# A change to a kernel

A Trainium2 kernel in Tile for eight cores. Each change is traced through the code before it is run; then its result is given, and at the end why.

## The inputs

From the reference program:

~~~python
D_MODEL = 1024
BATCH = 1
SEQ = 2048
DEPTH = 1
CTX_LEN = 256
GRID_W = 64
W_LRU = D_MODEL // 2
W_POOL = D_MODEL // 4
W_CONF = D_MODEL // 4
W_MIX = W_LRU + W_POOL + W_CONF
LRU_HEADS = 8
LRU_HD = W_LRU // LRU_HEADS
LRU_CONV = 4
LRU_C = 8.0
POOL_WINDOWS = (2, 4, 8, 16)
POOL_GROUPS = len(POOL_WINDOWS)
POOL_GD = W_POOL // POOL_GROUPS
CONF_K = 31
IN_WIDTHS = (W_LRU, W_LRU, W_POOL, W_POOL, W_CONF, W_CONF, W_CONF)
N_IN = sum(IN_WIDTHS)
IN_SPLITS = tuple(int(v) for v in np.cumsum(IN_WIDTHS)[:-1])
EPS = 1e-6
LN_EPS = 1e-5
kernel_name = "hybrid_lru_pool_conformer_dit"
~~~

## The kernel

This version passes the check below. Parts that the changes do not touch are left out, as marked.

~~~python
import numpy as np
import concourse.bass as bass
import concourse.tile as tile
from concourse import mybir
from concourse.libnrt import (
    PhysicalAddress,
    get_dma_mask_from_physical,
    logical_to_physical_core_id,
)
BF = mybir.dt.bfloat16
F32 = mybir.dt.float32
ACT = mybir.ActivationFunctionType
# ... lines 13 to 17 left out
def _pos_table():
    def enc(p):
        omega = 1.0 / (10000.0 ** (np.arange(256, dtype=np.float32) / np.float32(256)))
        ang = p[:, None].astype(np.float32) * omega[None, :].astype(np.float32)
        return np.concatenate([np.sin(ang), np.cos(ang)], axis=-1)
    row = np.repeat(np.arange(32), 64)
    col = np.tile(np.arange(64), 32)
    return np.concatenate([enc(row), enc(col)], axis=-1).astype(np.float32)
def _pos_halo_table():
    pos = _pos_table()
    t = np.zeros((8, 128, 1024), np.float32)
    for pid in range(8):
        left = ((pid + 7) % 8) * 256 + 240
        right = ((pid + 1) % 8) * 256
        t[pid, 0:16] = pos[left : left + 16]
        t[pid, 64:80] = pos[right : right + 16]
    return t
# ... lines 35 to 43 stand in the diff
    for pid in range(8):
        t[pid, :, 0] = 0.0 if pid == 0 else 1.0
        t[pid, :, 1] = 0.0 if pid == 7 else 1.0
        mA = np.ones((8, 2, 8), np.float32)
        nA = np.zeros((8, 2, 8), np.float32)
        mH = np.ones((8, 2, 8), np.float32)
        for u in range(8):
            if u < 4:
                mA[u, 0, 0] = 0.0
                for r in range(8):
                    if r >= pid:
# ... lines 55 to 63 left out
        for pt in range(2):
            for half in range(2):
                w = (2, 4, 8, 16)[2 * pt + half]
                ps = slice(64 * half, 64 * half + 64)
                for e in range(2):
                    for i in range(8):
                        tl = i if e == 0 else 248 + i
                        tg = pid * 256 + tl
                        cnt = min(tg + w // 2, 2048) - max(tg - w // 2, 0)
                        t[pid, ps, 386 + pt * 16 + e * 8 + i] = w / cnt
    return t
def kernel(tc, ins, outs):
# ... lines 76 to 78 left out
    from contextlib import ExitStack
    bf = ml_dtypes.bfloat16
    pos_d = nc.inline_tensor(_pos_table().astype(bf), name="pos_tab")
# ... lines 82 to 92 stand in the diff
            winv_np[64 * half : 64 * half + 64, pt] = 1.0 / (2, 4, 8, 16)[2 * pt + half]
    winv_d = nc.inline_tensor(winv_np, name="winv_tab")
    x, ctx = ins["x"], ins["ctx"]
    ET = mybir.EngineType
    with ExitStack() as es:
        sb = es.enter_context(tc.sbuf_pool(name="sb", bufs=1))
        wk = es.enter_context(tc.sbuf_pool(name="wk", bufs=2))
        pa_ = es.enter_context(tc.psum_pool(name="pa", bufs=4))
        pg_ = es.enter_context(tc.psum_pool(name="pg", bufs=4))
        es.enter_context(tc.manual_schedule(engines={ET.PE, ET.Activation, ET.DVE, ET.Pool, ET.SP}))
        def bank(pool, name, dt=F32):
            n = 512 if dt == F32 else 1024
            return pool.tile([128, n], dt, tag="a" if pool is pa_ else "g", name=name)
        rows_b = sb.tile([128, 128], BF, name="rows_b")
        rows_a = sb.tile([128, 128], BF, name="rows_a")
        nc.vector.memset(rows_b[:], 0.0)
        nc.vector.memset(rows_a[:], 0.0)
        xin = sb.tile([128, 3, 1024], BF, name="xin")
        pos = sb.tile([128, 3, 1024], BF, name="pos")
# ... lines 112 to 160 stand in the diff
        nc.vector.memset(plw[:], 0.0)
        w_in = sb.tile([128, 8, 2304], BF, tag="w_in", name="w_in")
        w_in_r = ins["w_in"][0].rearrange("(k p) n -> p k n", p=128)
        def load_w(c0, c1, k0=0, k1=8):
            nc.sync.dma_start(out=w_in[:, k0:k1, c0:c1], in_=w_in_r[:, k0:k1, c0:c1])
        load_w(0, 512, 0, 4)
        mexp = sb.tile([128, 3], F32, name="mexp")
        nc.vector.memset(mexp[:], -0.5)
        epst = sb.tile([128, 1], F32, name="epst")
        nc.vector.memset(epst[:], 1e-6)
        zeros = sb.tile([128, 256], BF, name="zeros")
        nc.vector.memset(zeros[:], 0.0)
        onef = sb.tile([128, 128], F32, name="onef")
        nc.vector.memset(onef[:], 1.0)
        oneb = sb.tile([128, 128], BF, name="oneb")
        nc.vector.memset(oneb[:], 1.0)
        mcol = sb.tile([128, 1], BF, name="mcol")
        nc.vector.memset(mcol[:], 1.0 / 256)
        cth = sb.tile([128, 2, 8], F32, name="cth")
        nc.scalar.activation(out=cth[:], in_=c_sb[:], func=ACT.Tanh, scale=0.5)
        csl = sb.tile([128, 2, 8], F32, name="csl")
        nc.vector.scalar_tensor_tensor(out=csl[:], in0=cth[:], scalar=1.0, in1=c_sb[:], op0=ALU.add, op1=ALU.mult)
# ... lines 183 to 195 stand in the diff
        def addpos(t):
            nc.vector.tensor_tensor(out=xp[:, t, :], in0=xin[:, t, :], in1=pos[:, t, :], op=ALU.add)
        def square(t):
            nc.scalar.activation(out=sq[:], in_=xp[:, t, :], func=ACT.Square, accum_out=ss[:, t : t + 1])
        def V(name, n, i=0):
            key, c0 = off[name]
            return vec[key][:, c0 + i : c0 + i + n]
        addpos(0)
# ... lines 204 to 209 stand in the diff
        every = sb.tile([128, 8, 6], F32, name="every")
# ... lines 211 to 231 stand in the diff
        xnorm(0)
        xnorm(1)
        rms(2, 3)
        nc.vector.tensor_copy(out=vec[1][:], in_=vps[1][:, 0:128])
        xnorm(2)
        load_w(0, 512, 4, 8)
        for wi, nm in ((0, "lru_wa"), (1, "lru_wx")):
            for h in range(2):
                nc.sync.dma_start(
# ... lines 241 to 249 stand in the diff
            nc.sync.dma_start(
# ... lines 251 to 260 stand in the diff
        nc.sync.dma_start(out=cpw[:], in_=ins["conf_pw"][0].rearrange("(k p) n -> p k n", p=128))
        w_out = sb.tile([128, 8, 1024], BF, name="w_out")
        w_out_r = ins["w_out"][0].rearrange("(k p) n -> p k n", p=128)
        nc.sync.dma_start(out=w_out[:, 4:8, :], in_=w_out_r[:, 4:8, :])
        nc.sync.dma_start(out=w_out[:, 0:4, :], in_=w_out_r[:, 0:4, :])
        lex = sb.tile([128, 8], F32, name="lex")
        nc.scalar.activation(out=lex[:], in_=nab[:], func=ACT.Exp)
        lln = sb.tile([128, 8], F32, name="lln")
# ... lines 269 to 287 stand in the diff
        nc.vector.tensor_tensor(out=modx[:], in0=ev[:, :, 0], in1=V("b_mod", 24), op=ALU.add)
        nc.vector.tensor_tensor(out=modc[:], in0=ev[:, 0:16, 1], in1=V("b_mod", 16), op=ALU.add)
        gsx = sb.tile([128, 8], F32, name="gsx")
# ... lines 291 to 316 stand in the diff
                nc.tensor.matmul(ps[:, 0 : hi - lo], lhsT=w_in[:, k, ct * 128 : ct * 128 + 128], rhs=hx[:, k, lo:hi], start=(k == 0), stop=(k == 7))
# ... lines 318 to 328 stand in the diff
            nc.scalar.copy(out=vs[:, 0:309], in_=ps[:, 0:309])
            vsl[j] = vs
        def conv(j):
            vs = vsl[j]
            cp = bank(pa_, "cp")
# ... lines 334 to 356 stand in the diff
                nc.scalar.activation(out=ti[:, d, :], in_=gi[:, 0:288], func=ACT.Tanh, bias=hb[:, 8 + u : 9 + u], scale=0.5)
                nc.gpsimd.tensor_scalar(out=y[:, d, :], in0=tr[:], scalar1=1.0, scalar2=sp2[:, u : u + 1], op0=ALU.add, op1=ALU.mult)
            tris[j] = (y, ti)
        def expo(j):
            y, _ = tris[j]
            nc.scalar.activation(out=aa[j][:], in_=y[:], func=ACT.Exp, scale=-2.0)
# ... lines 363 to 437 stand in the diff
            s4 = sb.tile([128, 288], F32, tag="s4", name="s4")
            nc.gpsimd.tensor_tensor(out=s4[:, 2:287], in0=s2[:, 1:286], in1=s2[:, 3:288], op=ALU.add)
            if t == 0:
                lohalf, hihalf = s2, s4
            else:
                s8 = sb.tile([128, 288], F32, name="s8")
                nc.gpsimd.tensor_tensor(out=s8[:, 4:285], in0=s4[:, 2:283], in1=s4[:, 6:287], op=ALU.add)
# ... lines 445 to 486 stand in the diff
                nc.vector.tensor_copy(out=pk[:, ai, :, d, :].rearrange("p k j -> p j k"), in_=src[:, d:8:2, sl])
        rx = sb.tile([128, 8, 32], F32, name="rx")
# ... lines 489 to 553 stand in the diff
            for h in range(2):
                ops[t, h] = bank(pa_, "ops")
                for m in (4, 5, 6, 7):
# ... lines 557 to 560 left out
        msk = lambda i: core[:, 2 + 128 * i : 130 + 128 * i].rearrange("p (u k r) -> p u k r", u=8, k=2)
        nc.vector.tensor_tensor(out=cA[:], in0=rxv[:, 0], in1=msk(0), op=ALU.mult)
        nc.vector.tensor_tensor(out=cA[:], in0=cA[:], in1=msk(1), op=ALU.add)
        nc.vector.tensor_tensor(out=cH[:], in0=rxv[:, 1], in1=msk(2), op=ALU.mult)
# ... lines 565 to 567 left out
        nc.vector.tensor_tensor_scan(out=hin[:, 0:64], data0=cAf[:, 0:64], data1=cHf[:, 0:64], initial=0.0, op0=ALU.mult, op1=ALU.add)
        nc.vector.tensor_tensor_scan(out=hin[:, 127:63:-1], data0=cAf[:, 127:63:-1], data1=cHf[:, 127:63:-1], initial=0.0, op0=ALU.mult, op1=ALU.add)
        for t in range(2):
            tsl = slice(t * 128, t * 128 + 128)
            zts = [wk.tile([128, 128], BF, name="zt%d" % j) for j in range(4)]
            for j in range(4):
                nc.vector.scalar_tensor_tensor(out=zts[j][:], in0=qq[:, 0, j, tsl], scalar=hin[:, j * 16 + 15 : j * 16 + 16], in1=z0[:, j, tsl], op0=ALU.mult, op1=ALU.add)
            for j in range(4):
                nc.vector.scalar_tensor_tensor(out=z[:, j, tsl], in0=qq[:, 1, j, tsl], scalar=hin[:, 64 + j * 16 : 65 + j * 16], in1=zts[j][:], op0=ALU.mult, op1=ALU.add)
# ... lines 577 to 584 stand in the diff
            for h in range(2):
                hsl = slice(h * 512, h * 512 + 512)
                nc.scalar.activation(out=sq[:, hsl], in_=ops[t, h][:], func=ACT.Square, accum_out=oss[:, t, h : h + 1])
                nc.vector.tensor_tensor(out=oG[:, hsl], in0=ops[t, h][:], in1=Gb[:, hsl], op=ALU.mult)
            nc.vector.tensor_tensor(out=om[:], in0=oss[:, t, 0:1], in1=oss[:, t, 1:2], op=ALU.add)
            ost = wk.tile([128, 1], F32, name="ost")
# ... lines 591 to 599 stand in the diff
                for arm in tc.SwitchCoreId([ET.Pool, ET.SP], n=512):
                    rank = arm.logical % 8
                    tgt = logical_to_physical_core_id(arm.logical - rank, arm.node_id_4, trn_type="TRN2")
                    pa = PhysicalAddress.from_phys(tgt)
                    if rank != 0:
                        mask = get_dma_mask_from_physical(int(arm) % 128, tgt)
                        cc.remote_dma(gat[:, rank * 2 + t, :], fin[t][:], remote_sem=cc.sems[t], pid=pa.pnc, routing_id=pa.rid, dma_engine_mask=mask)
                    else:
                        if t == 0:
                            cc.wait_entry_barrier(synchronizes=[gat[:]])
                        tot = 0
# ... lines 611 to 617 stand in the diff
~~~

## The check

Each version is built for the chip and then run in the instruction-level simulator with its race detector on. The run must end, and the outputs must be finite and agree with the reference within bounds. A version can fail by a data race, a semaphore race, a deadlock, NaN or inf, wrong values, a read of memory that it has not written, or a refusal by the build. The simulator fills memory that was never written with NaN and refuses most reads of bytes that still belong to an earlier tile. Tile gives a tile its slot at its first write; tiles of one tag take their slots in the order in which the code first writes them, while other ready work may be reordered; a deadlock over slots is found when the kernel is built. The race detector takes semaphore waits and drains, with what follows from them, as order. Queue order serves between TensorE's matmuls and transposes, except in the row-tile case below; on another engine it does not order a compute instruction's write after an earlier compute instruction's read, whatever the distance. It also counts as data races, when nothing orders them, two engines on one PSUM bank and 32-partition quadrant, reads included; two matmuls from different row tiles of one tiling mode into one bank and quadrant; and two Pool instructions in which different Q7 cores both read or both write the same 16 partitions, the cores being counted from each operand's start partition. A wait on an engine's compute instruction covers its earlier compute instructions. Most reads of SBUF or PSUM bytes last written under another tensor's name are refused, padding included.

## Change 1, to the kernel above

~~~diff
--- before.py
+++ after.py
@@ -35,9 +35,11 @@
 NMASK = 128
 NC_COLS = 2 + 3 * NMASK + 32
 def _edge_table():
-    t = np.ones((8, 128, 2), np.float32)
-    t[0, :, 0] = 0.0
-    t[7, :, 1] = 0.0
+    t = np.ones((8, 128, 67), np.float32)
+    t[0, :, 0:16] = 0.0
+    t[7, :, 16:32] = 0.0
+    t[0, :, 32:34] = 0.0
+    t[7, :, 66:67] = 0.0
     return t
 def _core_table():
     t = np.zeros((8, 128, NC_COLS), np.float32)
@@ -82,11 +84,12 @@
     posh_d = nc.inline_tensor(_pos_halo_table().astype(bf), name="posh_tab")
     edge_d = nc.inline_tensor(_edge_table(), name="edge_tab")
     core_d = nc.inline_tensor(_core_table(), name="core_tab")
-    id_d = nc.inline_tensor(np.eye(128, dtype=np.float32).astype(bf), name="ident_tab")
-    cen_np = np.zeros((128, 2, 128), np.float32)
-    cen_np[:, 0, :] = np.eye(128) - 1.0 / 256
-    cen_np[:, 1, :] = -1.0 / 256
-    cen_d = nc.inline_tensor(cen_np.astype(bf), name="center_tab")
+    con_np = np.zeros((128, 128 + 32 + 256), np.float32)
+    con_np[:, 0:128] = np.eye(128)
+    con_np[:, 128:160] = np.tile(np.eye(32), (4, 1))
+    con_np[:, 160:288] = np.eye(128) - 1.0 / 256
+    con_np[:, 288:416] = -1.0 / 256
+    con_d = nc.inline_tensor(con_np.astype(bf), name="const_tab")
     winv_np = np.zeros((128, 2), np.float32)
     for pt in range(2):
         for half in range(2):
@@ -112,49 +115,48 @@
         nc.vector.memset(xin[:, 2, :], 0.0)
         nc.vector.memset(pos[64:128, 2, :], 0.0)
         off = {}
-        def rows(eng, tile_, key, name, ap, n):
-            c0 = off.get(key, 0)
-            eng.dma_start(out=tile_[c0 : c0 + n, :], in_=ap)
+        def rows(key, name, ap, n):
+            c0 = off.get(key, 0 if key == 0 else 64)
+            nc.gpsimd.dma_start(out=(rows_b, rows_a)[key][c0 : c0 + n, :], in_=ap)
             off[name] = (key, c0)
             off[key] = c0 + n
-        def rb(eng, name, ap, n):
-            rows(eng, rows_b, 0, name, ap, n)
-        def ra(eng, name, ap, n):
-            rows(eng, rows_a, 1, name, ap, n)
         c_sb = sb.tile([128, 2, 8], BF, name="c_sb")
         nc.scalar.dma_start(out=c_sb[:, 0, :], in_=ins["c"][:, :].rearrange("o (p k) -> p (o k)", k=8))
         nc.scalar.dma_start(out=c_sb[:, 1, :], in_=ins["c_ctx"][:].rearrange("(p k) -> p k", k=8))
-        ident = sb.tile([128, 128], BF, name="ident")
-        nc.scalar.dma_start(out=ident[:], in_=id_d[:, :])
-        rb(nc.scalar, "b_mod", ins["b_mod"][0].rearrange("(r p) -> r p", p=128), 24)
-        rb(nc.scalar, "g_pre", ins["g_pre"][0].rearrange("(r p) -> r p", p=128), 8)
-        wmod = sb.tile([128, 8, 384], BF, tag="wmod", name="wmod")
-        nc.scalar.dma_start(out=wmod[:], in_=ins["w_mod"][0].rearrange("(p k) n -> p k n", k=8))
+        con = sb.tile([128, 416], BF, name="con")
+        nc.scalar.dma_start(out=con[:], in_=con_d[:, :])
+        ident = con[:, 0:128]
         pid = nc.sync.partition_id()
         r0 = pid * 256
         nc.sync.dma_start(out=xin[:, 0:2, :], in_=x[0, bass.ds(r0, 256), :].rearrange("(t p) d -> p t d", p=128))
         nc.sync.dma_start(out=pos[:, 0:2, :], in_=pos_d[bass.ds(r0, 256), :].rearrange("(t p) d -> p t d", p=128))
         prv = nc.s_assert_within((pid + 7) % 8, 0, 7)
         nxt = nc.s_assert_within((pid + 1) % 8, 0, 7)
-        nc.sync.dma_start(out=pos[0:80, 2, :], in_=posh_d[bass.ds(pid, 1), 0:80, :].rearrange("o p n -> p (o n)"))
         nc.sync.dma_start(out=xin[0:16, 2, :], in_=x[0, bass.ds(prv * 256 + 240, 16), :])
         nc.sync.dma_start(out=xin[64:80, 2, :], in_=x[0, bass.ds(nxt * 256, 16), :])
         nc.sync.dma_start(out=xin[82:114, 2, :], in_=ctx[0, bass.ds(pid * 32, 32), :])
+        nc.sync.dma_start(out=pos[0:80, 2, :], in_=posh_d[bass.ds(pid, 1), 0:80, :].rearrange("o p n -> p (o n)"))
         nc.sync.dma_start(out=xin[80:82, 2, :], in_=ctx[0, bass.ds(prv * 32 + 30, 2), :])
         nc.sync.dma_start(out=xin[114:115, 2, :], in_=ctx[0, bass.ds(nxt * 32, 1), :])
-        edge = sb.tile([128, 2], F32, name="edge")
+        wmod = sb.tile([128, 8, 384], BF, tag="wmod", name="wmod")
+        nc.scalar.dma_start(out=wmod[:], in_=ins["w_mod"][0].rearrange("(p k) n -> p k n", k=8))
+        edge = sb.tile([128, 67], F32, name="edge")
         nc.sync.dma_start(out=edge[:], in_=edge_d[bass.ds(pid, 1), :, :].rearrange("o p n -> p (o n)"))
-        rb(nc.gpsimd, "lam", ins["lru_lambda"][0].rearrange("d (r p) -> (d r) p", p=128), 8)
-        rb(nc.gpsimd, "conv_w", ins["lru_conv_w"][0].rearrange("t (r p) -> (t r) p", p=128), 16)
-        rb(nc.gpsimd, "conv_b", ins["lru_conv_b"][0].rearrange("(r p) -> r p", p=128), 4)
-        rb(nc.gpsimd, "ba", ins["lru_ba"][0].rearrange("d (r p) -> (d r) p", p=128), 8)
-        rb(nc.gpsimd, "bx", ins["lru_bx"][0].rearrange("d (r p) -> (d r) p", p=128), 8)
-        ra(nc.gpsimd, "dw", ins["conf_dw"][0].rearrange("t (r p) -> (t r) p", p=128), 62)
-        ra(nc.gpsimd, "pool_scale", ins["pool_scale"][0].rearrange("(r p) -> r p", p=128), 2)
-        ra(nc.gpsimd, "dw_b", ins["conf_dw_b"][0].rearrange("(r p) -> r p", p=128), 2)
-        ra(nc.gpsimd, "ln_g", ins["conf_ln_g"][0].rearrange("(r p) -> r p", p=128), 2)
-        ra(nc.gpsimd, "ln_b", ins["conf_ln_b"][0].rearrange("(r p) -> r p", p=128), 2)
-        ra(nc.gpsimd, "g_post", ins["g_post"][0].rearrange("(r p) -> r p", p=128), 8)
+        rows(0, "b_mod", ins["b_mod"][0].rearrange("(r p) -> r p", p=128), 24)
+        rows(0, "g_pre", ins["g_pre"][0].rearrange("(r p) -> r p", p=128), 8)
+        rows(0, "lam", ins["lru_lambda"][0].rearrange("d (r p) -> (d r) p", p=128), 8)
+        rows(0, "conv_w", ins["lru_conv_w"][0].rearrange("t (r p) -> (t r) p", p=128), 16)
+        rows(0, "conv_b", ins["lru_conv_b"][0].rearrange("(r p) -> r p", p=128), 4)
+        rows(0, "ba", ins["lru_ba"][0].rearrange("d (r p) -> (d r) p", p=128), 8)
+        rows(0, "bx", ins["lru_bx"][0].rearrange("d (r p) -> (d r) p", p=128), 8)
+        dwr = ins["conf_dw"][0]
+        nc.gpsimd.dma_start(out=rows_a[0:56, :].rearrange("r (s c) -> r s c", c=32), in_=dwr[0:28, :].rearrange("(m s) (g c) -> m g s c", s=4, c=32))
+        nc.gpsimd.dma_start(out=rows_a[56:64, 0:96].rearrange("r (s c) -> r s c", c=32), in_=dwr[28:31, :].rearrange("s (g c) -> g s c", c=32))
+        rows(1, "dw_b", ins["conf_dw_b"][0].rearrange("(r p) -> r p", p=128), 2)
+        rows(1, "ln_g", ins["conf_ln_g"][0].rearrange("(r p) -> r p", p=128), 2)
+        rows(1, "ln_b", ins["conf_ln_b"][0].rearrange("(r p) -> r p", p=128), 2)
+        rows(1, "pool_scale", ins["pool_scale"][0].rearrange("(r p) -> r p", p=128), 2)
+        rows(1, "g_post", ins["g_post"][0].rearrange("(r p) -> r p", p=128), 8)
         gw = sb.tile([128, 2, 2, 4, 128], BF, name="gw")
         nc.vector.memset(gw[:], 0.0)
         plw = sb.tile([128, 2, 128], BF, name="plw")
@@ -183,13 +185,13 @@
         cs = sb.tile([128, 8, 2], BF, name="cs")
         nc.vector.tensor_scalar(out=cs[:].rearrange("p k v -> p v k"), in0=csl[:], scalar1=0.5, scalar2=None, op0=ALU.mult)
         pm = bank(pa_, "pm")
+        vec = [sb.tile([128, 128], F32, name="vec%d" % i) for i in range(2)]
+        vps = [bank(pa_, "vps%d" % i, BF) for i in range(2)]
+        nc.tensor.transpose(vps[0][:, 0:128], rows_b[:], ident)
         for j in range(3):
             for k in range(8):
                 nc.tensor.matmul(pm[:, 2 * j : 2 * j + 2], lhsT=wmod[:, k, j * 128 : (j + 1) * 128], rhs=cs[:, k, :], start=(k == 0), stop=(k == 7))
-        vec = [sb.tile([128, 128], F32, name="vec%d" % i) for i in range(2)]
-        vps = [bank(pa_, "vps%d" % i, BF) for i in range(2)]
-        nc.tensor.transpose(vps[0][:, 0:128], rows_b[:], ident[:])
-        nc.tensor.transpose(vps[1][:, 0:128], rows_a[:], ident[:])
+        nc.tensor.transpose(vps[1][:, 0:128], rows_a[:], ident)
         xp = xin
         ss = sb.tile([128, 3], F32, name="ss")
         sq = sb.tile([128, 1024], BF, name="sq")
@@ -204,6 +206,19 @@
         square(0)
         addpos(1)
         square(1)
+        nc.vector.tensor_copy(out=vec[0][:], in_=vps[0][:, 0:128])
+        lab = sb.tile([128, 8], F32, name="lab")
+        nc.vector.tensor_scalar(out=lab[:], in0=V("lam", 8), scalar1=-1.0, scalar2=None, op0=ALU.mult)
+        nab = sb.tile([128, 8], F32, name="nab")
+        nc.vector.tensor_tensor(out=nab[:], in0=lab[:], in1=V("lam", 8), op=ALU.min)
+        hb = sb.tile([128, 16], F32, name="hb")
+        nc.vector.tensor_scalar(out=hb[:], in0=V("ba", 16), scalar1=0.5, scalar2=None, op0=ALU.mult)
+        ms = sb.tile([128, 3], F32, name="ms")
+        rstd = sb.tile([128, 3], F32, name="rstd")
+        def rms(lo, hi):
+            nc.vector.tensor_scalar(out=ms[:, lo:hi], in0=ss[:, lo:hi], scalar1=1.0 / 1024, scalar2=1e-6, op0=ALU.mult, op1=ALU.add)
+            nc.gpsimd.tensor_tensor(out=rstd[:, lo:hi], in0=ms[:, lo:hi], in1=mexp[:, lo:hi], op=ALU.pow)
+        rms(0, 2)
         mine = sb.tile([128, 6], F32, name="mine")
         nc.vector.tensor_copy(out=mine[:], in_=pm[:, 0:6])
         nc.vector.memset(w_in[:, 4, 0:2], 0.0)
@@ -211,21 +226,8 @@
         with tc.collective(replica_groups=GROUPS, shared_outs=[every[:]], sems=1) as cc:
             cc.remote_dma_broadcast_einops(every[:], mine[:], remote_sem=cc.sems[0], repeat="R p f -> S p R f")
             cc.wait_inc(cc.sems[0], 16, acquire=[every[:]])
-        ms = sb.tile([128, 3], F32, name="ms")
-        rstd = sb.tile([128, 3], F32, name="rstd")
-        def rms(lo, hi):
-            nc.vector.tensor_scalar(out=ms[:, lo:hi], in0=ss[:, lo:hi], scalar1=1.0 / 1024, scalar2=1e-6, op0=ALU.mult, op1=ALU.add)
-            nc.gpsimd.tensor_tensor(out=rstd[:, lo:hi], in0=ms[:, lo:hi], in1=mexp[:, lo:hi], op=ALU.pow)
-        nc.vector.tensor_copy(out=vec[0][:], in_=vps[0][:, 0:128])
-        rms(0, 2)
         addpos(2)
         square(2)
-        lab = sb.tile([128, 8], F32, name="lab")
-        nc.vector.tensor_scalar(out=lab[:], in0=V("lam", 8), scalar1=-1.0, scalar2=None, op0=ALU.mult)
-        nab = sb.tile([128, 8], F32, name="nab")
-        nc.vector.tensor_tensor(out=nab[:], in0=lab[:], in1=V("lam", 8), op=ALU.min)
-        hb = sb.tile([128, 16], F32, name="hb")
-        nc.vector.tensor_scalar(out=hb[:], in0=V("ba", 16), scalar1=0.5, scalar2=None, op0=ALU.mult)
         xn = pos
         def xnorm(t):
             nc.vector.tensor_scalar(out=xn[:, t, :], in0=xp[:, t, :], scalar1=rstd[:, t : t + 1], scalar2=None, op0=ALU.mult)
@@ -241,9 +243,11 @@
                     out=gw[64 * h : 64 * h + 64, wi, :, :, 64 * h : 64 * h + 64].rearrange("p d j o -> p (d j) o"),
                     in_=ins[nm][0].rearrange("d (j h) i o -> h i (d j) o", h=2)[h],
                 )
+        load_w(1024, 1280)
         load_w(1536, 2048)
-        load_w(1024, 1280)
         load_w(512, 1024)
+        core = sb.tile([128, NC_COLS], F32, name="core")
+        nc.sync.dma_start(out=core[:], in_=core_d[bass.ds(pid, 1), :, :].rearrange("o p n -> p (o n)"))
         load_w(1280, 1536)
         load_w(2048, 2304)
         for h in range(2):
@@ -251,10 +255,6 @@
                 out=plw[64 * h : 64 * h + 64, :, 64 * h : 64 * h + 64],
                 in_=ins["pool_w"][0].rearrange("(j h) i o -> h i j o", h=2)[h],
             )
-        core = sb.tile([128, NC_COLS], F32, name="core")
-        nc.sync.dma_start(out=core[:], in_=core_d[bass.ds(pid, 1), :, :].rearrange("o p n -> p (o n)"))
-        cenm = sb.tile([128, 2, 128], BF, name="cenm")
-        nc.sync.dma_start(out=cenm[:], in_=cen_d[:, :, :])
         winv = sb.tile([128, 2], F32, name="winv")
         nc.sync.dma_start(out=winv[:], in_=winv_d[:, :])
         cpw = sb.tile([128, 2, 256], BF, name="cpw")
@@ -269,19 +269,8 @@
         nc.scalar.activation(out=lln[:], in_=lex[:], func=ACT.Ln, bias=1.0)
         dum = sb.tile([128, 1], F32, name="dum")
         nc.scalar.activation(out=dum[:], in_=epst[:], func=ACT.Tanh)
-        diag = sb.tile([128, 16, 128], BF, name="diag")
-        cdiag = sb.tile([128, 62, 128], BF, name="cdiag")
-        def select(dst, src, n):
-            nc.gpsimd.affine_select(
-                out=dst, in_=src.unsqueeze(2).broadcast_to([128, n, 128]), pattern=[[0, n], [-1, 128]],
-                compare_op=ALU.is_equal, fill=0.0, base=0, channel_multiplier=1)
-        select(diag[:], V("conv_w", 16), 16)
-        select(cdiag[:, 0:31, :], V("dw", 31), 31)
-        select(cdiag[:, 31:62, :], V("dw", 31, 31), 31)
         sp = sb.tile([128, 8], F32, name="sp")
-        nc.vector.scalar_tensor_tensor(out=sp[:], in0=lab[:], scalar=0.0, in1=lln[:], op0=ALU.max, op1=ALU.add)
         sp2 = sb.tile([128, 8], F32, name="sp2")
-        nc.vector.tensor_scalar(out=sp2[:], in0=sp[:], scalar1=2.0, scalar2=None, op0=ALU.mult)
         modx = sb.tile([128, 24], F32, name="modx")
         modc = sb.tile([128, 16], F32, name="modc")
         ev = every[:].rearrange("p r (j v) -> p (r j) v", v=2)
@@ -291,26 +280,46 @@
         gsc = sb.tile([128, 8], F32, name="gsc")
         nc.vector.scalar_tensor_tensor(out=gsx[:], in0=modx[:, 8:16], scalar=1.0, in1=V("g_pre", 8), op0=ALU.add, op1=ALU.mult)
         nc.vector.scalar_tensor_tensor(out=gsc[:], in0=modc[:, 8:16], scalar=1.0, in1=V("g_pre", 8), op0=ALU.add, op1=ALU.mult)
+        hsc = sb.tile([128, 8, 67], F32, name="hsc")
+        hsh = sb.tile([128, 8, 67], F32, name="hsh")
+        for dst, vx, vc in ((hsc, gsx[:], gsc[:]), (hsh, modx[:, 0:8], modc[:, 0:8])):
+            for lo, hi, v in ((0, 32, vx), (32, 67, vc)):
+                nc.gpsimd.tensor_tensor(
+                    out=dst[:, :, lo:hi], in0=v.unsqueeze(2).broadcast_to([128, 8, hi - lo]),
+                    in1=edge[:, lo:hi].unsqueeze(1).broadcast_to([128, 8, hi - lo]), op=ALU.mult)
+        diag = sb.tile([128, 16, 128], BF, name="diag")
+        nc.gpsimd.affine_select(
+            out=diag[:], in_=V("conv_w", 16).unsqueeze(2).broadcast_to([128, 16, 128]), pattern=[[0, 16], [-1, 128]],
+            compare_op=ALU.is_equal, fill=0.0, base=0, channel_multiplier=1)
+        w4d = sb.tile([128, 64, 32], BF, name="w4d")
+        nc.gpsimd.tensor_tensor(
+            out=w4d[:], in0=vec[1][:, 0:64].unsqueeze(2).broadcast_to([128, 64, 32]),
+            in1=con[:, 128:160].unsqueeze(1).broadcast_to([128, 64, 32]), op=ALU.mult)
         NT = 323
         hx = sb.tile([128, 8, NT], BF, name="hx")
-        tps = [bank(pa_ if k % 2 else pg_, "tp", BF) for k in range(8)]
+        tps = [bank(pg_, "tp", BF) for _ in range(2)]
+        tph = bank(pg_, "tph", BF)
         for k in range(8):
             ks = slice(k * 128, k * 128 + 128)
-            nc.tensor.transpose(tps[k][:, 16:144], xn[:, 0, ks], ident[:])
-            nc.tensor.transpose(tps[k][:, 144:272], xn[:, 1, ks], ident[:])
+            o = (k % 4) * 256
+            nc.tensor.transpose(tps[k // 4][:, o : o + 128], xn[:, 0, ks], ident)
+            nc.tensor.transpose(tps[k // 4][:, o + 128 : o + 256], xn[:, 1, ks], ident)
         for k in range(8):
-            tp = tps[k]
             ks = slice(k * 128, k * 128 + 128)
-            nc.tensor.transpose(tp[:, 0:16], xn[0:16, 2, ks], ident[0:16, 0:16])
-            nc.tensor.transpose(tp[:, 272:323], xn[64:115, 2, ks], ident[64:115, 64:115])
-            for lo, hi, g, m in ((0, 288, gsx, modx), (288, 323, gsc, modc)):
-                if k % 8 in (1, 4, 6):
-                    nc.scalar.activation(out=hx[:, k, lo:hi], in_=tp[:, lo:hi], func=ACT.Identity, scale=g[:, k : k + 1], bias=m[:, k : k + 1])
-                else:
-                    nc.vector.tensor_scalar(out=hx[:, k, lo:hi], in0=tp[:, lo:hi], scalar1=g[:, k : k + 1], scalar2=m[:, k : k + 1], op0=ALU.mult, op1=ALU.add)
-        ml, mr = edge[:, 0:1], edge[:, 1:2]
-        for lo, hi, m in ((0, 16, ml), (272, 288, mr), (288, 290, ml), (322, 323, mr)):
-            nc.vector.tensor_scalar(out=hx[:, :, lo:hi], in0=hx[:, :, lo:hi], scalar1=m, scalar2=None, op0=ALU.mult)
+            nc.tensor.transpose(tph[:, k * 68 : k * 68 + 16], xn[0:16, 2, ks], ident[0:16, 0:16])
+            nc.tensor.transpose(tph[:, k * 68 + 16 : k * 68 + 67], xn[64:115, 2, ks], ident[64:115, 64:115])
+        for k in range(8):
+            src = tps[k // 4][:, (k % 4) * 256 : (k % 4) * 256 + 256]
+            if k % 2:
+                nc.scalar.activation(out=hx[:, k, 16:272], in_=src, func=ACT.Identity, scale=gsx[:, k : k + 1], bias=modx[:, k : k + 1])
+            else:
+                nc.vector.tensor_scalar(out=hx[:, k, 16:272], in0=src, scalar1=gsx[:, k : k + 1], scalar2=modx[:, k : k + 1], op0=ALU.mult, op1=ALU.add)
+        htmp = sb.tile([128, 8, 67], F32, name="htmp")
+        nc.vector.tensor_tensor(out=htmp[:], in0=tph[:, 0:544].rearrange("p (k c) -> p k c", c=68)[:, :, 0:67], in1=hsc[:], op=ALU.mult)
+        nc.vector.tensor_tensor(out=hx[:, :, 272:323], in0=htmp[:, :, 16:67], in1=hsh[:, :, 16:67], op=ALU.add)
+        nc.vector.tensor_tensor(out=hx[:, :, 0:16], in0=htmp[:, :, 0:16], in1=hsh[:, :, 0:16], op=ALU.add)
+        nc.vector.scalar_tensor_tensor(out=sp[:], in0=lab[:], scalar=0.0, in1=lln[:], op0=ALU.max, op1=ALU.add)
+        nc.vector.tensor_scalar(out=sp2[:], in0=sp[:], scalar1=2.0, scalar2=None, op0=ALU.mult)
         def inproj(ct, lo, hi, name, pool=None):
             ps = bank(pool or pa_, name)
             for k in range(8):
@@ -318,11 +327,11 @@
             return ps
         hs = sb.tile([128, 8, 288], BF, name="hs")
         pp = sb.tile([128, 8, 288], BF, name="pp")
-        xc = sb.tile([128, 4, 288], BF, name="xc")
+        xc = [sb.tile([128, 288], BF, name="xc%d" % j) for j in range(4)]
         aa = [sb.tile([128, 2, 288], F32, name="aa%d" % j) for j in range(4)]
         t2 = [sb.tile([128, 2, 288], BF, name="t2%d" % j) for j in range(4)]
         cx = [sb.tile([128, 2, 288], BF, name="cx%d" % j) for j in range(4)]
-        vsl, grs = {}, {}
+        vsl, cps_, tris = {}, {}, {}
         def vin(j):
             ps = inproj(j, 14, 323, "vin")
             vs = wk.tile([128, 310], BF, name="vs")
@@ -334,23 +343,15 @@
             for seg0, n, o in ((0, 256, 0), (274, 32, 256)):
                 for tap in range(4):
                     nc.tensor.matmul(cp[:, o : o + n], lhsT=diag[:, tap * 4 + j, :], rhs=vs[:, seg0 + tap : seg0 + tap + n], start=(tap == 0), stop=(tap == 3))
-            cps_[j] = cp
-        def xcev(j):
-            nc.vector.tensor_scalar(out=xc[:, j, :], in0=cps_[j][:, 0:288], scalar1=V("conv_b", 1, j), scalar2=None, op0=ALU.add)
-        cps_ = {}
-        ixs = [sb.tile([128, 2, 288], BF, name="ix%d" % j) for j in range(4)]
-        def ixm(j):
-            for d in range(2):
-                nc.vector.scalar_tensor_tensor(out=ixs[j][:, d, :], in0=tris[j][1][:, d, :], scalar=1.0, in1=xc[:, j, :], op0=ALU.add, op1=ALU.mult)
-        tris = {}
+            nc.vector.tensor_scalar(out=xc[j][:], in0=cp[:, 0:288], scalar1=V("conv_b", 1, j), scalar2=None, op0=ALU.add)
         def gates(j):
             y = wk.tile([128, 2, 288], F32, name="y")
             ti = wk.tile([128, 2, 288], BF, name="ti")
             for d in range(2):
                 gr = bank(pg_, "gr")
-                nc.tensor.matmul(gr[:, 0:288], lhsT=gw[:, 0, d, j, :], rhs=xc[:, j, :], start=True, stop=True)
+                nc.tensor.matmul(gr[:, 0:288], lhsT=gw[:, 0, d, j, :], rhs=xc[j][:], start=True, stop=True)
                 gi = bank(pg_, "gi")
-                nc.tensor.matmul(gi[:, 0:288], lhsT=gw[:, 1, d, j, :], rhs=xc[:, j, :], start=True, stop=True)
+                nc.tensor.matmul(gi[:, 0:288], lhsT=gw[:, 1, d, j, :], rhs=xc[j][:], start=True, stop=True)
                 u = d * 4 + j
                 tr = wk.tile([128, 288], F32, name="tr")
                 nc.scalar.activation(out=tr[:], in_=gr[:, 0:288], func=ACT.Tanh, bias=hb[:, u : u + 1], scale=0.5)
@@ -363,75 +364,33 @@
             nc.scalar.activation(out=t2[j][:], in_=y[:], func=ACT.Tanh)
         def dseg(d, lo, hi):
             return slice(lo, hi) if d == 0 else slice(hi - 1, lo - 1 if lo > 0 else None, -1)
-        def prep(j):
+        ixs = [sb.tile([128, 2, 288], BF, name="ix%d" % j) for j in range(4)]
+        def ixm(j):
+            nc.vector.scalar_tensor_tensor(out=ixs[j][:], in0=tris[j][1][:], scalar=1.0, in1=xc[j][:].unsqueeze(1).broadcast_to([128, 2, 288]), op0=ALU.add, op1=ALU.mult)
+        def cxm(j):
+            nc.vector.scalar_tensor_tensor(out=cx[j][:], in0=aa[j][:], scalar=1.0, in1=ixs[j][:], op0=ALU.add, op1=ALU.mult)
+        def pscan(j):
             for d in range(2):
-                w = 2 * j + d
-                nc.vector.scalar_tensor_tensor(out=cx[j][:, d, :], in0=aa[j][:, d, :], scalar=1.0, in1=ixs[j][:, d, :], op0=ALU.add, op1=ALU.mult)
                 for lo, hi in ((0, 256), (256, 288)):
                     sl = dseg(d, lo, hi)
-                    nc.vector.tensor_tensor_scan(out=pp[:, w, sl], data0=aa[j][:, d, sl], data1=zeros[:, 0 : hi - lo], initial=1.0, op0=ALU.mult, op1=ALU.add)
+                    nc.vector.tensor_tensor_scan(out=pp[:, 2 * j + d, sl], data0=aa[j][:, d, sl], data1=zeros[:, 0 : hi - lo], initial=1.0, op0=ALU.mult, op1=ALU.add)
         zc = sb.tile([128, 2, 288], BF, name="zc")
-        cth2 = {}
+        cgp, cvp, cth2 = {}, {}, {}
         def conf_g(t):
-            gg = inproj(14 + t, 0, 288, "cg")
-            th = wk.tile([128, 288], BF, name="cth2")
-            nc.scalar.activation(out=th[:], in_=gg[:, 0:288], func=ACT.Tanh, scale=0.5)
-            cth2[t] = th
+            cgp[t] = inproj(14 + t, 0, 288, "cg")
+        def conf_tanh(t):
+            cth2[t] = sb.tile([128, 288], BF, name="cth2_%d" % t)
+            nc.scalar.activation(out=cth2[t][:], in_=cgp[t][:, 0:288], func=ACT.Tanh, scale=0.5)
         def conf_v(t):
-            vv = inproj(12 + t, 0, 288, "cv")
-            nc.vector.scalar_tensor_tensor(out=zc[:, t, :], in0=cth2[t][:], scalar=1.0, in1=vv[:, 0:288], op0=ALU.add, op1=ALU.mult)
+            cvp[t] = inproj(12 + t, 0, 288, "cv")
+        def conf_z(t):
+            nc.vector.scalar_tensor_tensor(out=zc[:, t, :], in0=cth2[t][:], scalar=1.0, in1=cvp[t][:, 0:288], op0=ALU.add, op1=ALU.mult)
         vp = sb.tile([128, 2, 288], F32, name="vp")
         def pool_in(t):
             ps = inproj(8 + t, 0, 288, "pv")
-            nc.scalar.copy(out=vp[:, t, :], in_=ps[:, 0:288])
-        vin(0)
-        G = sb.tile([128, 8], F32, name="G")
-        nc.vector.tensor_tensor(out=G[:], in0=modx[:, 16:24], in1=V("g_post", 8), op=ALU.mult)
-        Gb = sb.tile([128, 1024], BF, name="Gb")
-        gds = sb.tile([128, 8, 128], BF, name="gds")
-        for h in range(2):
-            gbp = bank(pg_, "gbps")
-            for q in range(4):
-                k = h * 4 + q
-                gd = gds[:, k, :]
-                nc.vector.tensor_scalar(out=gd, in0=ident[:], scalar1=G[:, k : k + 1], scalar2=None, op0=ALU.mult)
-                nc.tensor.matmul(gbp[:, q * 128 : q * 128 + 128], lhsT=oneb[:], rhs=gd, start=True, stop=True)
-            nc.scalar.copy(out=Gb[:, h * 512 : h * 512 + 512], in_=gbp[:])
-        vin(1)
-        conv(0)
-        xcev(0)
-        vin(2)
-        conv(1)
-        xcev(1)
-        gates(0)
-        vin(3)
-        conv(2)
-        xcev(2)
-        ixm(0)
-        conf_g(0)
-        gates(1)
-        expo(0)
-        conv(3)
-        xcev(3)
-        prep(0)
-        conf_v(0)
-        ixm(1)
-        conf_g(1)
-        gates(2)
-        expo(1)
-        conf_v(1)
-        prep(1)
-        pool_in(0)
-        pool_in(1)
-        ixm(2)
-        gates(3)
-        expo(2)
-        prep(2)
-        ixm(3)
-        expo(3)
-        prep(3)
-        accs = []
-        for t in range(2):
+            nc.vector.tensor_copy(out=vp[:, t, :], in_=ps[:, 0:288])
+        accs = {}
+        def window(t):
             acc = sb.tile([128, 288], F32, name="pacc%d" % t)
             s2 = sb.tile([128, 288], F32, tag="s2", name="s2")
             nc.gpsimd.tensor_tensor(out=s2[:, 1:288], in0=vp[:, t, 0:287], in1=vp[:, t, 1:288], op=ALU.add)
@@ -445,42 +404,139 @@
                 s16 = sb.tile([128, 288], F32, name="s16")
                 nc.gpsimd.tensor_tensor(out=s16[:, 8:281], in0=s8[:, 4:277], in1=s8[:, 12:285], op=ALU.add)
                 lohalf, hihalf = s8, s16
-            for half, s in ((0, lohalf), (1, hihalf)):
+            for half, s_ in ((0, lohalf), (1, hihalf)):
                 hp = slice(64 * half, 64 * half + 64)
-                nc.gpsimd.tensor_copy(out=acc[hp, 16:272], in_=s[hp, 16:272])
+                nc.gpsimd.tensor_copy(out=acc[hp, 16:272], in_=s_[hp, 16:272])
             for e, c0 in ((0, 16), (1, 264)):
                 nc.gpsimd.tensor_tensor(out=acc[:, c0 : c0 + 8], in0=acc[:, c0 : c0 + 8], in1=core[:, 386 + t * 16 + e * 8 : 386 + t * 16 + e * 8 + 8], op=ALU.mult)
-            accs.append(acc)
-        dds = []
-        for t in range(2):
-            dd = sb.tile([128, 256], BF, name="dd%d" % t)
-            nc.vector.scalar_tensor_tensor(out=dd[:], in0=accs[t][:, 16:272], scalar=winv[:, t : t + 1], in1=vp[:, t, 16:272], op0=ALU.mult, op1=ALU.subtract)
-            dds.append(dd)
-        ccp = []
-        for t in range(2):
-            ps = bank(pg_, "ccps")
-            for tap in range(31):
-                nc.tensor.matmul(ps[:, 0:256], lhsT=cdiag[:, tap * 2 + t, :], rhs=zc[:, t, 1 + tap : 257 + tap], start=(tap == 0), stop=(tap == 30))
-            ccp.append(ps)
-        gps = {}
+            accs[t] = acc
+        G = sb.tile([128, 8], F32, name="G")
+        gds = sb.tile([128, 8, 128], BF, name="gds")
+        Gb = sb.tile([128, 1024], BF, name="Gb")
+        def gate_rows():
+            nc.vector.tensor_tensor(out=G[:], in0=modx[:, 16:24], in1=V("g_post", 8), op=ALU.mult)
+            for k in range(8):
+                nc.vector.tensor_scalar(out=gds[:, k, :], in0=ident, scalar1=G[:, k : k + 1], scalar2=None, op0=ALU.mult)
+            for h in range(2):
+                gbp = bank(pg_, "gbps")
+                for q in range(4):
+                    nc.tensor.matmul(gbp[:, q * 128 : q * 128 + 128], lhsT=oneb[:], rhs=gds[:, h * 4 + q, :], start=True, stop=True)
+                nc.scalar.copy(out=Gb[:, h * 512 : h * 512 + 512], in_=gbp[:])
+        vin(0)
+        vin(1)
+        conv(0)
+        gates(0)
+        vin(2)
+        conv(1)
+        ixm(0)
+        pool_in(0)
+        gates(1)
+        expo(0)
+        vin(3)
+        conv(2)
+        cxm(0)
+        ixm(1)
+        pool_in(1)
+        gates(2)
+        expo(1)
+        conv(3)
+        pscan(0)
+        cxm(1)
+        ixm(2)
+        conf_g(0)
+        gates(3)
+        expo(2)
+        conf_g(1)
+        conf_tanh(0)
+        conf_tanh(1)
+        pscan(1)
+        cxm(2)
+        ixm(3)
+        expo(3)
+        conf_v(0)
+        conf_z(0)
+        conf_v(1)
+        conf_z(1)
+        pscan(2)
+        cxm(3)
+        window(0)
+        window(1)
         sr = [sb.tile([128, 2, 288], BF, name="sr%d" % j) for j in range(4)]
         for j in range(4):
             nc.scalar.activation(out=sr[j][:], in_=t2[j][:], func=ACT.Sqrt, scale=0.25)
         S = sb.tile([128, 8, 256], BF, tag="wmod", name="S")
-        def silu_gate(m, ps):
-            nc.scalar.activation(out=S[:, m, :], in_=ps[:, 0:256], func=ACT.Silu)
-        yc = sb.tile([128, 2, 256], BF, name="yc")
-        hdwb = V("dw_b", 2)
-        for t in range(2):
-            nc.scalar.activation(out=yc[:, t, :], in_=ccp[t][:, 0:256], func=ACT.Identity, scale=0.5, bias=hdwb[:, t : t + 1])
-        for j in range(4):
+        gps = {}
+        def gate_in(m, ct):
+            gps[m] = inproj(ct, 16, 272, "gps")
+        def silu_gate(m):
+            nc.scalar.activation(out=S[:, m, :], in_=gps[m][:, 0:256], func=ACT.Silu)
+        def local(j):
             b = wk.tile([128, 2, 288], BF, name="b")
             nc.vector.tensor_tensor(out=b[:], in0=cx[j][:], in1=sr[j][:], op=ALU.mult)
             for d in range(2):
-                w = 2 * j + d
                 for lo, hi in ((0, 256), (256, 288)):
                     sl = dseg(d, lo, hi)
-                    nc.vector.tensor_tensor_scan(out=hs[:, w, sl], data0=aa[j][:, d, sl], data1=b[:, d, sl], initial=0.0, op0=ALU.mult, op1=ALU.add)
+                    nc.vector.tensor_tensor_scan(out=hs[:, 2 * j + d, sl], data0=aa[j][:, d, sl], data1=b[:, d, sl], initial=0.0, op0=ALU.mult, op1=ALU.add)
+        pscan(3)
+        z4 = sb.tile([128, 8, 284], BF, name="z4")
+        for g in range(8):
+            t, q = g // 4, g % 4
+            ps = bank(pg_, "z4ps")
+            for s_ in range(4):
+                nc.tensor.matmul(ps[32 * s_ : 32 * s_ + 32, 0:284], lhsT=ident[:, 32 * q : 32 * q + 32], rhs=zc[:, t, 1 + s_ : 285 + s_], start=True, stop=True)
+            nc.scalar.copy(out=z4[:, g, :], in_=ps[:, 0:284])
+        gate_in(0, 4)
+        gate_in(1, 5)
+        ccp = []
+        for t in range(2):
+            ps = bank(pg_, "ccps")
+            for m in range(8):
+                for q in range(4):
+                    g = t * 4 + q
+                    nc.tensor.matmul(ps[32 * q : 32 * q + 32, 0:256], lhsT=w4d[:, m * 8 + g, :], rhs=z4[:, g, 4 * m : 4 * m + 256], start=(m == 0), stop=(m == 7))
+            ccp.append(ps)
+        yc = sb.tile([128, 2, 256], BF, name="yc")
+        for t in range(2):
+            nc.scalar.activation(out=yc[:, t, :], in_=ccp[t][:, 0:256], func=ACT.Identity, scale=0.5, bias=V("dw_b", 1, t))
+        silu_gate(0)
+        silu_gate(1)
+        gate_in(2, 6)
+        cps = []
+        for t in range(2):
+            ps = bank(pg_, "cenps")
+            for k in range(2):
+                nc.tensor.matmul(ps[:, 0:256], lhsT=con[:, 160:288] if k == t else con[:, 288:416], rhs=yc[:, k, :], start=(k == 0), stop=(k == 1))
+            cps.append(ps)
+        csq = sb.tile([128, 2, 256], BF, name="csq")
+        cen = sb.tile([128, 2, 256], BF, name="cen")
+        for t in range(2):
+            nc.scalar.activation(out=csq[:, t, :], in_=cps[t][:, 0:256], func=ACT.Square)
+        for t in range(2):
+            nc.scalar.copy(out=cen[:, t, :], in_=cps[t][:, 0:256])
+        silu_gate(2)
+        gate_in(3, 7)
+        silu_gate(3)
+        vps_ = bank(pg_, "varps")
+        for tb in range(2):
+            for k in range(2):
+                nc.tensor.matmul(vps_[:, tb : tb + 1], lhsT=csq[:, k, tb * 128 : tb * 128 + 128], rhs=mcol[:], start=(k == 0), stop=(k == 1))
+        gate_in(4, 10)
+        silu_gate(4)
+        gate_in(5, 11)
+        silu_gate(5)
+        local(0)
+        dds = []
+        for t in range(2):
+            dd = sb.tile([128, 256], BF, name="dd%d" % t)
+            nc.vector.scalar_tensor_tensor(out=dd[:], in0=accs[t][:, 16:272], scalar=winv[:, t : t + 1], in1=vp[:, t, 16:272], op0=ALU.mult, op1=ALU.subtract)
+            dds.append(dd)
+        local(1)
+        local(2)
+        var = sb.tile([128, 2], F32, name="var")
+        nc.vector.tensor_scalar(out=var[:], in0=vps_[:, 0:2], scalar1=1e-5, scalar2=None, op0=ALU.add)
+        rs = sb.tile([128, 2], F32, name="rs")
+        nc.gpsimd.tensor_tensor(out=rs[:], in0=var[:], in1=mexp[:, 0:2], op=ALU.pow)
+        local(3)
         pk = sb.tile([128, 2, 2, 2, 4], F32, name="pk")
         for ai, src in ((0, pp), (1, hs)):
             for d, sl in ((0, slice(287, 254, -32)), (1, slice(0, 257, 256))):
@@ -489,65 +545,42 @@
         with tc.collective(replica_groups=GROUPS, shared_outs=[rx[:]], sems=1) as cc:
             cc.remote_dma_broadcast_einops(rx[:], pk[:].rearrange("p a k d j -> p (a k d j)"), remote_sem=cc.sems[0], repeat="R p f -> S p R f")
             cc.wait_inc(cc.sems[0], 16, acquire=[rx[:]])
-        def gate_in(m, ct):
-            gps[m] = inproj(ct, 16, 272, "gps")
-            silu_gate(m, gps[m])
-        gate_in(0, 4)
-        cps = []
-        for t in range(2):
-            ps = bank(pg_, "cenps")
-            for k in range(2):
-                nc.tensor.matmul(ps[:, 0:256], lhsT=cenm[:, 0 if k == t else 1, :], rhs=yc[:, k, :], start=(k == 0), stop=(k == 1))
-            cps.append(ps)
-        csq = sb.tile([128, 2, 256], BF, name="csq")
-        cen = sb.tile([128, 2, 256], BF, name="cen")
-        for t in range(2):
-            nc.scalar.activation(out=csq[:, t, :], in_=cps[t][:, 0:256], func=ACT.Square)
-        for t in range(2):
-            nc.scalar.copy(out=cen[:, t, :], in_=cps[t][:, 0:256])
-        gate_in(1, 5)
-        vps_ = bank(pg_, "varps")
-        for tb in range(2):
-            for k in range(2):
-                nc.tensor.matmul(vps_[:, tb : tb + 1], lhsT=csq[:, k, tb * 128 : tb * 128 + 128], rhs=mcol[:], start=(k == 0), stop=(k == 1))
-        var = sb.tile([128, 2], F32, name="var")
-        nc.vector.tensor_scalar(out=var[:], in0=vps_[:, 0:2], scalar1=1e-5, scalar2=None, op0=ALU.add)
-        rs = sb.tile([128, 2], F32, name="rs")
-        nc.gpsimd.tensor_tensor(out=rs[:], in0=var[:], in1=mexp[:, 0:2], op=ALU.pow)
-        gate_in(2, 6)
-        gate_in(3, 7)
         z0 = sb.tile([128, 4, 256], BF, name="z0")
         qq = sb.tile([128, 2, 4, 256], BF, name="qq")
         z = sb.tile([128, 8, 256], BF, name="z")
         hsum = sb.tile([128, 4, 256], BF, name="hsum")
-        nc.vector.tensor_tensor(out=hsum[:], in0=hs[:, 0:8:2, 0:256], in1=hs[:, 1:8:2, 0:256], op=ALU.add)
         rd = wk.tile([128, 2, 128], F32, name="rd")
         for tb in range(2):
-            nc.vector.tensor_scalar(out=rd[:, tb, :], in0=ident[:], scalar1=rs[:, tb : tb + 1], scalar2=None, op0=ALU.mult)
+            nc.vector.tensor_scalar(out=rd[:, tb, :], in0=ident, scalar1=rs[:, tb : tb + 1], scalar2=None, op0=ALU.mult)
         rps = bank(pg_, "rps")
         for tb in range(2):
             nc.tensor.matmul(rps[:, tb * 128 : tb * 128 + 128], lhsT=onef[:], rhs=rd[:, tb, :], start=True, stop=True)
-        gate_in(4, 10)
-        gate_in(5, 11)
+        nc.vector.tensor_tensor(out=hsum[:], in0=hs[:, 0:8:2, 0:256], in1=hs[:, 1:8:2, 0:256], op=ALU.add)
+        nrm = sb.tile([128, 2, 256], BF, name="nrm")
+        yl = sb.tile([128, 2, 256], BF, name="yl")
+        for t in range(2):
+            nc.vector.tensor_tensor(out=nrm[:, t, :], in0=rps[:, 0:256], in1=cen[:, t, :], op=ALU.mult)
+            nc.scalar.activation(out=yl[:, t, :], in_=nrm[:, t, :], func=ACT.Silu, scale=V("ln_g", 1, t), bias=V("ln_b", 1, t))
+        pls = []
+        for t in range(2):
+            ps = bank(pg_, "plps")
+            nc.tensor.matmul(ps[:, 0:256], lhsT=plw[:, t, :], rhs=dds[t][:], start=True, stop=True)
+            pls.append(ps)
+        gate_in(6, 16)
+        silu_gate(6)
+        gate_in(7, 17)
+        silu_gate(7)
         nc.vector.tensor_tensor(out=z0[:], in0=hsum[:], in1=S[:, 0:4, :], op=ALU.mult)
+        for t in range(2):
+            nc.vector.scalar_tensor_tensor(out=z[:, 4 + t, :], in0=pls[t][:, 0:256], scalar=V("pool_scale", 1, t), in1=S[:, 4 + t, :], op0=ALU.mult, op1=ALU.mult)
         for d in range(2):
             nc.vector.tensor_tensor(out=qq[:, d], in0=pp[:, d:8:2, 0:256], in1=S[:, 0:4, :], op=ALU.mult)
-        nrm = sb.tile([128, 2, 256], BF, name="nrm")
-        yl = sb.tile([128, 2, 256], BF, name="yl")
-        for t in range(2):
-            nc.vector.tensor_tensor(out=nrm[:, t, :], in0=rps[:, 0:256], in1=cen[:, t, :], op=ALU.mult)
-            nc.scalar.activation(out=yl[:, t, :], in_=nrm[:, t, :], func=ACT.Silu, scale=V("ln_g", 1, t), bias=V("ln_b", 1, t))
-        for t in range(2):
-            ps = bank(pg_, "plps")
-            nc.tensor.matmul(ps[:, 0:256], lhsT=plw[:, t, :], rhs=dds[t][:], start=True, stop=True)
-            nc.vector.scalar_tensor_tensor(out=z[:, 4 + t, :], in0=ps[:, 0:256], scalar=V("pool_scale", 1, t), in1=S[:, 4 + t, :], op0=ALU.mult, op1=ALU.mult)
-        gate_in(6, 16)
-        gate_in(7, 17)
         for t in range(2):
             ps = bank(pg_, "pwps")
             for k in range(2):
                 nc.tensor.matmul(ps[:, 0:256], lhsT=cpw[:, k, t * 128 : t * 128 + 128], rhs=yl[:, k, :], start=(k == 0), stop=(k == 1))
             nc.vector.tensor_tensor(out=z[:, 6 + t, :], in0=ps[:, 0:256], in1=S[:, 6 + t, :], op=ALU.mult)
+        gate_rows()
         nc.scalar.activation(out=dum[:], in_=epst[:], func=ACT.Sqrt)
         ops = {}
         for t in range(2):
@@ -577,8 +610,8 @@
         fin = [sb.tile([128, 1024], BF, name="fin%d" % t) for t in range(2)]
         oss = sb.tile([128, 2, 2], F32, name="oss")
         for t in range(2):
-            for j in range(4):
-                for h in range(2):
+            for h in range(2):
+                for j in range(4):
                     nc.tensor.matmul(ops[t, h][:], lhsT=z[:, j, t * 128 : t * 128 + 128], rhs=w_out[:, j, h * 512 : h * 512 + 512], start=False, stop=(j == 3))
             oG = wk.tile([128, 1024], BF, name="oG")
             om = wk.tile([128, 1], F32, name="om")
@@ -591,9 +624,10 @@
             nc.scalar.activation(out=ost[:], in_=om[:], func=ACT.Sqrt, scale=1.0 / 1024, bias=epst[:])
             orr = wk.tile([128, 1], F32, name="orr")
             nc.vector.reciprocal(out=orr[:], in_=ost[:])
-            for h in range(2):
-                hsl = slice(h * 512, h * 512 + 512)
-                nc.vector.scalar_tensor_tensor(out=fin[t][:, hsl], in0=oG[:, hsl], scalar=orr[:], in1=xp[:, t, hsl], op0=ALU.mult, op1=ALU.add)
+            oS = wk.tile([128, 512], BF, name="oS")
+            nc.scalar.activation(out=oS[:], in_=oG[:, 512:1024], func=ACT.Copy, scale=orr[:])
+            nc.vector.scalar_tensor_tensor(out=fin[t][:, 0:512], in0=oG[:, 0:512], scalar=orr[:], in1=xp[:, t, 0:512], op0=ALU.mult, op1=ALU.add)
+            nc.vector.tensor_tensor(out=fin[t][:, 512:1024], in0=oS[:], in1=xp[:, t, 512:1024], op=ALU.add)
         gat = sb.tile([128, 16, 1024], BF, tag="w_in", name="gat")
         with tc.collective(replica_groups=GROUPS, shared_outs=[gat[:]], sems=2) as cc:
             for t in range(2):
@@ -611,7 +645,9 @@
                         for r in range(1, 8):
                             src = logical_to_physical_core_id(arm.logical + r, arm.node_id_4, trn_type="TRN2")
                             tot += bin(get_dma_mask_from_physical(src, tgt)).count("1")
-                        nc.sync.dma_start(out=out[0, t * 128 : t * 128 + 128, :], in_=fin[t][:])
+                        if t == 0:
+                            for o in range(2):
+                                nc.sync.dma_start(out=out[0, o * 128 : o * 128 + 128, :], in_=fin[o][:])
                         cc.wait_inc(cc.sems[t], tot, acquire=[gat[:, 2 + t : 16 : 2, :]])
                         for r in range(1, 8):
                             nc.sync.dma_start(out=out[0, r * 256 + t * 128 : r * 256 + t * 128 + 128, :], in_=gat[:, r * 2 + t, :])
~~~

### Trace

1. Inventory, in diff order.
   - `_edge_table` grows from 2 to 67 columns.
   - `ident_tab` and `center_tab` merge into `con` [128,416].
   - `rows` uses only the Pool queue, with key 1 starting at row 64. `conf_dw` goes into `rows_a[0:64]` in two DMAs.
   - The first transpose, `vec[0]`, `hb` and `rms(0,2)` move earlier, and `load_w` calls and `core` are reordered.
   - `cdiag` goes. `hsc`, `hsh`, `w4d`, `htmp` and `z4` appear.
   - Input transposes go to two `tp` banks plus `tph`, all in tag "g".
   - `xc` splits in four, and the phase order of `vin/conv/gates/ixm/cxm/pscan` changes.
   - The 31-tap convolution becomes 8 steps over `z4`.
   - `gate_rows` moves late. The output matmul loop puts `h` outside. `oS` is new. Rank 0 stores both `fin` tiles in the `t == 0` arm.

2. Row packing. Key 0 takes 24+8+8+16+4+8+8 = 76 rows. Key 1 takes 64..65 `dw_b`, 66..67 `ln_g`, 68..69 `ln_b`, 70..71 `pool_scale`, 72..79 `g_post`. There is no overlap with rows 0..63. `rows_a[56:64, 96:128]` gets no DMA; `nc.vector.memset(rows_a[:], 0.0)` supplies it, so the 32nd tap is zero rather than unwritten.

3. Is the first `conf_dw` DMA legal? Its destination is [56,4,32]; its source `"(m s) (g c) -> m g s c"` is [7,8,4,32]. Both hold 7168 elements, and row-major order gives r = m*8+g. The strides m=1024 and g=32 do not merge, so the source keeps four dimensions. Partitions come from destination dim 0 only, and later steps stay inside the row. Whether the builder accepts unequal ranks, or four dimensions, is not decided by any printed line; the Trainium skill does not say. This stays a risk. The second DMA is [8,3,32] on both sides.

4. Convolution algebra. After the transpose, `vec[1]` at partition 32s+c, column m*8+g holds tap 4m+s of channel 32g+c. `w4d` multiplies by `np.tile(np.eye(32),(4,1))`, giving a 32-wide diagonal per s. `z4` at partition 32s+c holds `zc` from column 1+s. For m=0 the read is columns 0:256, for m=3 12:268, for m=7 28:284; `z4` has 284 columns, and s=3 reads `zc[4:288]` of 288. The sum reaches `zc[1+4m+s+i]`, the old `1+tap`. Group g = t*4+q lands at partitions 32q, matching channel 32g of tile t.

5. Do the column tiles disturb each other's accumulation? `ps[32*q : 32*q+32, 0:256]` opens four interleaved groups in one bank, each with `start=(m == 0)`. PSUM's zero region is bank × 32-partition quadrant, as the Trainium skill's PSUM page states, so each start clears only its own quadrant. All use K=128, one row tile, so no row-tile conflict arises. The z4ps matmuls are single and behave the same.

6. `tph` layout. For k=0 columns 0:16 and 16:67, for k=3 204:220 and 220:271, for k=7 476:492 and 492:543, of 1024. A 2-byte transpose writes pairs; 51 elements zero one more slot, column 68k+67, which is the spare column. Starts 136k and 136k+32 bytes are word aligned. Row groups are 16 rows at 0 and 51 rows at 64: spans of 32 and 64 rows, hence different tiling modes, and the repeats within one mode use the same row tile. `tps` offsets are 0,256,512,768 plus 256, ending at 1024.

7. Edge values. Left halo is columns 0:16; partitions 64..114 give 16:32 right halo, 32:34 previous context, 34:66 own context, 66 next context. The table zeros 0:16 and 32:34 on core 0 and 16:32 and 66 on core 7, the old masks. `hsc` and `hsh` carry the mask on scale and shift, so a masked column becomes 0. `hx` 0:16, 16:272 and 272:323 are all written before `inproj`.

8. Slots in tag "a": vps0, pm, vps1, vin0, vin1, cp0, vin2, cp1, pv0, vin3, cp2, pv1, cp3, cg0, cg1, cv0, cv1, gps0..7, ops×4. Four back from `cv0` is `pv1`, read already; from gps2 it is cv0, read by `conf_z(0)`; from the first `ops` it is gps4, read by `silu_gate(4)`. Every release precedes the new write in code order.

9. Tag "g": tps0, tps1, tph, sixteen gr/gi, z4ps×8, ccps×2, cenps×2, varps, rps, plps×2, pwps×2, gbps×2. varps needs ccps0, read by `yc` before it. plps0 and plps1 need the cenps pair, read by `csq` and `cen`. pwps0 needs varps, read by `var`; pwps1 needs rps, read by both `nrm` lines. gbps0 and gbps1 need plps0 and plps1, read by the `z[:, 4 + t, :]` lines before `gate_rows()`. No cycle appears.

10. Work-pool slots of 2. `vs`: vin(2) follows conv(0), and vin(3) follows conv(1). `y`: gates(2) follows expo(0), gates(3) follows expo(1). `ti`: gates(2) follows ixm(1), with ixm(0) earlier. `cth2` moved to per-t tiles; `conf_g(1)` before the tanh calls touches none of them and is harmless.

11. Moved reads. `rms(0,2)` reads `ss[:, 0:2]` after both squares, and `mexp` is set. `sp2` now sits after `hx`, but before gates(0). `window` reads `vp` after both `pool_in` and `core` after its DMA. `dds` reads `accs` after `window`. `S` reuses "wmod" long after the pm matmuls.

12. Do concurrent readers of `tps[0]`, ACT for odd k and DVE for even, collide in one bank? Tile serializes two engines on one bank within a tensor, which covers these reads. Pool never touches PSUM in the new lines: `hsc`, `w4d` and `rs` take SBUF operands.

13. Are the new Pool operations safe between Q7 cores? `hsc`, `hsh`, `diag` and `w4d` all start at partition 0, so core numbers agree. `window` keeps the old body with `hp` starting at 64; its accesses of `acc` are dependent ones, which Tile joins with waits.

14. ACT `Copy` with `scale=orr[:]`: a [128,1] pointer scale is an ordinary ACTIVATE operand. `oS` adds one bf16 rounding on half the columns, small for the bounds.

15. Tail. In the `t == 0` arm rank 0 stores `fin[0]` and `fin[1]`; both are finished before the collective opens, in the `for t` loop above. The rows are 0:128 and 128:256, disjoint from r*256 for r ≥ 1. `cc.wait_inc(cc.sems[t], tot, ...)` is unaltered, so semaphore counts hold.

16. Space: removed cdiag 15872, cenm 512, ident 256, cth2 1152; added w4d 4096, z4 4544, three head tables 6432, con 832, oS 2048, cth2 1152, edge 260. Net growth is about 1.5 KiB, and the full total cannot be formed.

17. Weighing: no order, slot, coverage or value fault was found. The riskiest new access in memory is the interleaved column-tile accumulation, closed by the per-quadrant zero region. What remains open is a build refusal of the four-dimensional `conf_dw` source. A pass is the forecast.

Verdict before the run: it passes the check (chance of passing: 73 in 100).

### Result

The version was refused by the build.

~~~text
ValueError: Not enough space for pool "wk" with 22.6875 kb per partition, max_allocated=0 in MemoryType.SB. There was 21.6875 kb per partition left
Pool allocated at kernel.py:120
~~~

## Why change 1 failed

Another version passed the same check. Against the failing version:

~~~diff
--- before.py
+++ after.py
@@ -150,8 +150,9 @@
         rows(0, "ba", ins["lru_ba"][0].rearrange("d (r p) -> (d r) p", p=128), 8)
         rows(0, "bx", ins["lru_bx"][0].rearrange("d (r p) -> (d r) p", p=128), 8)
         dwr = ins["conf_dw"][0]
-        nc.gpsimd.dma_start(out=rows_a[0:56, :].rearrange("r (s c) -> r s c", c=32), in_=dwr[0:28, :].rearrange("(m s) (g c) -> m g s c", s=4, c=32))
-        nc.gpsimd.dma_start(out=rows_a[56:64, 0:96].rearrange("r (s c) -> r s c", c=32), in_=dwr[28:31, :].rearrange("s (g c) -> g s c", c=32))
+        for s_ in range(4):
+            n = 64 if s_ < 3 else 56
+            nc.gpsimd.dma_start(out=rows_a[0:n, 32 * s_ : 32 * s_ + 32], in_=dwr[s_:31:4, :].rearrange("m (g c) -> m g c", c=32))
         rows(1, "dw_b", ins["conf_dw_b"][0].rearrange("(r p) -> r p", p=128), 2)
         rows(1, "ln_g", ins["conf_ln_g"][0].rearrange("(r p) -> r p", p=128), 2)
         rows(1, "ln_b", ins["conf_ln_b"][0].rearrange("(r p) -> r p", p=128), 2)
@@ -330,7 +331,6 @@
         xc = [sb.tile([128, 288], BF, name="xc%d" % j) for j in range(4)]
         aa = [sb.tile([128, 2, 288], F32, name="aa%d" % j) for j in range(4)]
         t2 = [sb.tile([128, 2, 288], BF, name="t2%d" % j) for j in range(4)]
-        cx = [sb.tile([128, 2, 288], BF, name="cx%d" % j) for j in range(4)]
         vsl, cps_, tris = {}, {}, {}
         def vin(j):
             ps = inproj(j, 14, 323, "vin")
@@ -365,6 +365,7 @@
         def dseg(d, lo, hi):
             return slice(lo, hi) if d == 0 else slice(hi - 1, lo - 1 if lo > 0 else None, -1)
         ixs = [sb.tile([128, 2, 288], BF, name="ix%d" % j) for j in range(4)]
+        cx = ixs
         def ixm(j):
             nc.vector.scalar_tensor_tensor(out=ixs[j][:], in0=tris[j][1][:], scalar=1.0, in1=xc[j][:].unsqueeze(1).broadcast_to([128, 2, 288]), op0=ALU.add, op1=ALU.mult)
         def cxm(j):
@@ -461,7 +462,7 @@
         cxm(3)
         window(0)
         window(1)
-        sr = [sb.tile([128, 2, 288], BF, name="sr%d" % j) for j in range(4)]
+        sr = t2
         for j in range(4):
             nc.scalar.activation(out=sr[j][:], in_=t2[j][:], func=ACT.Sqrt, scale=0.25)
         S = sb.tile([128, 8, 256], BF, tag="wmod", name="S")
~~~

The build ran out of SBUF. The message decides it: pool `wk` needs 22.6875 KiB per partition and 21.6875 KiB is left, so it is 1024 bytes short.

With each tile rounded up to 32 bytes (inferred: it reproduces the message), one `wk` set is `vs` 640, `y` 2304, `ti`, `tr` and `b` 1152 each, `rd` 1024, `oG` 2048, `oS` 1024, four `zt` 1024 and `om`, `ost`, `orr` 96. That is 11616 bytes; `bufs=2` makes 23232, exactly 22.6875 KiB.

The change adds 2048 bytes there for `oS` and moves 1152 out with `cth2`, a net 896. In `sb` it adds `con` 832, `hsc`, `hsh`, `htmp` 6432, `w4d` 4096, `z4` 4544, two `cth2_` tiles 1152 and 256 for `edge`. It removes `cdiag` 15872, `ident` 256 and `cenm` 512, a net 672. Growth is 1568 bytes; a shortfall of 1024 means the earlier kernel had only 544 spare.

The repair drops the separate `cx` (`cx = ixs`) and `sr` (`sr = t2`), 4608 bytes each. This is a cure: `cxm` and the `Sqrt` become same-shape in-place updates, and the printed code reads neither old value afterwards.

On a chip. The build refuses this version, so no program exists and nothing reaches a chip.

The trace in hindsight. Step 16 went wrong. Its growth, 1572 bytes before rounding, is right, but it ended with "the full total cannot be formed" and treated the growth as harmless without knowing the slack.

Nearly all tile shapes are printed. The `sb` tiles of the changed kernel sum to about 190,300 bytes, counting 512 each for `cA`, `cH` and `hin`; their allocations are not printed, but slices to column 127 suggest the size, with F32 assumed. Two `wk` sets add 23024 before rounding. That gives roughly 213,300 against the Trainium skill's SBUF figure of about 208 KiB usable, 212,992 bytes. The sum was therefore over the limit before rounding, and should have been added up in bytes.

Step 17 named the four-dimensional `conf_dw` source as the only thing left open, although step 16 had left the SBUF total open too. The message does not answer the `conf_dw` risk, and neither does the passing version, which replaces that source with four three-dimensional ones. Step 14 checked `oS` only for legality and rounding; step 16 did count its two 1024-byte slots, but against no limit.

To carry over. When a change trades one large SBUF tile for several smaller ones and adds a tile to a `bufs=2` pool, add up both pools in bytes, each `wk` tile twice, and compare with about 208 KiB. A net growth of 1.5 KiB is no comfort until the remaining slack is known.
